# A change to a kernel

A Trainium2 kernel in Tile for eight cores. Each change is traced through the code before it is run; then its result is given, and at the end why.

## The inputs

From the reference program:

~~~python
D_MODEL = 1024
BATCH = 1
SEQ = 4096
DEPTH = 1
CHUNK = 64
MEM_LEN = 256
D_MIX = D_MODEL
HEAD_DIM = 64
SSM_WIDTH = D_MIX // 2
SSM_HEADS = SSM_WIDTH // HEAD_DIM
SSM_GROUPS = 2
SSM_STATE = 128
CONV_WIDTH = 4
CONV_DIM = SSM_WIDTH + 2 * SSM_GROUPS * SSM_STATE
SSM_IN = CONV_DIM + SSM_WIDTH + SSM_HEADS
RWKV_WIDTH = D_MIX // 4
RWKV_HEADS = RWKV_WIDTH // HEAD_DIM
DECAY_LORA = 64
AAA_LORA = 64
RWKV_IN = 4 * RWKV_WIDTH + DECAY_LORA + AAA_LORA
XATTN_WIDTH = D_MIX - SSM_WIDTH - RWKV_WIDTH
XATTN_HEADS = XATTN_WIDTH // HEAD_DIM
XATTN_IN = 2 * XATTN_WIDTH
IN_WIDTH = SSM_IN + RWKV_IN + XATTN_IN
NORM_EPS = 1e-6
LNX_EPS = 64e-5
L2_EPS = 1e-12
kernel_name = "hymba_ssd_rwkv7_memxattn_trunk"
_first_inputs = setup_float32
_narrow_inputs = setup_float32
~~~

The reference program's inputs, by name, type and shape, before any split over the cores:

~~~text
x: bfloat16 [1, 4096, 1024]
mem: bfloat16 [1, 256, 1024]
mem_norm_w: bfloat16 [1024]
w_mem_kv: bfloat16 [1024, 512]
pre_norm_w: bfloat16 [1, 1024]
w_in: bfloat16 [1, 1024, 3208]
conv_w: bfloat16 [1, 4, 1024]
conv_b: bfloat16 [1, 1024]
dt_bias: bfloat16 [1, 8]
a_log: bfloat16 [1, 8]
d_skip: bfloat16 [1, 8]
ssm_norm_w: bfloat16 [1, 512]
shift_mu: bfloat16 [1, 1152]
w0: bfloat16 [1, 256]
w2: bfloat16 [1, 64, 256]
a0: bfloat16 [1, 256]
a2: bfloat16 [1, 64, 256]
k_k: bfloat16 [1, 256]
k_a: bfloat16 [1, 256]
r_k: bfloat16 [1, 4, 64]
lnx_w: bfloat16 [1, 256]
lnx_b: bfloat16 [1, 256]
w_out: bfloat16 [1, 1024, 1024]
post_norm_w: bfloat16 [1, 1024]
~~~

## The kernel

This version passes the check below. Parts that the changes do not touch are left out, as marked.

~~~python
import numpy as np
import concourse.bass as bass
import concourse.tile as tile
from concourse import mybir
from concourse.libnrt import CoreAddress, get_dma_mask_from_physical, logical_to_physical_core_id
F32 = mybir.dt.float32
BF = mybir.dt.bfloat16
AF = mybir.ActivationFunctionType
OP = mybir.AluOpType
AX = mybir.AxisListType
T = 512
NT = 4
D = 1024
KC = 8
CX, CB, CC, CZ, CDT = 0, 512, 768, 1024, 1536
CR = 1544
CK, CV, CG, CL = CR + 256, CR + 512, CR + 768, CR + 1024
CQ = CR + 1152
CXG = CQ + 256
IN_W = 3208
GROUPS = [list(range(8))]
def input_shard_spec():
    return {}
def kernel(tc, ins, outs):
    nc = tc.nc
    V, S, G, PE, SP = nc.vector, nc.scalar, nc.gpsimd, nc.tensor, nc.sync
# ... lines 27 to 31 left out
    eye = np.eye(128, dtype=np.float32)
    si = np.arange(128)[:, None]
    ti = np.arange(128)[None, :]
    SU = (si < ti).astype(np.float32)
    U = (si <= ti).astype(np.float32)
    SL = (si > ti).astype(np.float32)
# ... lines 38 to 43 left out
    for p in range(8):
        for i in range(8):
            for j in range(8):
                tab[p, :, i * 8 + j] = 1.0 if i < j < p else 0.0
            tab[p, :, 64 + i] = 0.0 if i < p else -1e30
        tab[p, :, 72] = 1.0 if p > 0 else 0.0
    tab_d = nc.inline_tensor(tab, name="k_tab")
    class Meter:
        def __init__(self, eng, fixed, rate):
            self.eng, self.fixed, self.rate, self.t = eng, fixed, rate, 0.0
        def __getattr__(self, name):
            fn = getattr(self.eng, name)
            def call(*a, **k):
                o = k.get("out", a[0] if a else None)
                try:
                    n = 1
                    for d in o.shape[1:]:
                        n *= d
                    self.t += self.fixed + n * self.rate
                except (AttributeError, TypeError):
                    pass
                return fn(*a, **k)
            return call
    V = Meter(nc.vector, 65.0, 0.8)
    S = Meter(nc.scalar, 90.0, 0.85)
    def evac(dst, src, scale=None):
        lag = V.t - S.t
        if abs(lag) > 3000:
            V.t = S.t = 0.0
            V.t = 3000.0 if lag > 0 else 0.0
            S.t = 3000.0 if lag < 0 else 0.0
        if S.t <= V.t:
            S.activation(dst, src, AF.Copy)
        else:
            V.tensor_copy(out=dst, in_=src)
    from contextlib import ExitStack
    with ExitStack() as es:
        cp = es.enter_context(tc.sbuf_pool(name="const", bufs=1))
        wp = es.enter_context(tc.sbuf_pool(name="work", bufs=2))
        pp = es.enter_context(tc.psum_pool(name="ps", bufs=6))
        tp = es.enter_context(tc.psum_pool(name="tp", bufs=2))
        def ps():
            return pp.tile([128, 512], F32, name="ps", tag="ps")
        def tps():
            return tp.tile([128, 1024], BF, name="tps", tag="tps")
        def b1024(name):
            return wp.tile([128, D], BF, name=name, tag="b1024", bufs=5)
        def b512(name):
            return wp.tile([128, 512], BF, name=name, tag="b512", bufs=5)
        def f512(name):
            return wp.tile([128, 512], F32, name=name, tag="f512", bufs=2)
        x2 = x[0]
        def load_x(i):
            t = b1024("xrow")
            SP.dma_start(out=t[:], in_=x2[bass.ds(pid * 512 + i * 128, 128), :])
            return t
        cb = cp.tile([128, 8 * 128], BF, name="cb")
        pn = cp.tile([8, 128], BF, name="pn")
        xh = b1024("xh")
        tabt = cp.tile([128, 80], F32, name="tabt")
        cft = cp.tile([128, 256], F32, name="cft")
        xrows = [load_x(i) for i in range(NT)]
        S.dma_start(out=cb[:], in_=cbf_d[:, :])
        S.dma_start(out=pn[:], in_=ins["pre_norm_w"][0].rearrange("(n p) -> n p", p=128))
        S.preload_act_table_set("natural_log_exp_and_others")
        SP.dma_start(out=xh[0:3, :], in_=x2[bass.ds((pid * 512 + 4093) % 4096, 3), :])
        SP.dma_start(out=tabt[:], in_=tab_d[bass.ds(pid, 1), :, :].rearrange("a p f -> (a p) f"))
        ident = cb[:, 0:128]
        mask4 = cb[:, 128:384].unsqueeze(1).to_broadcast([128, 2, 256])
        sl4 = cb[:, 384:512].unsqueeze(1).to_broadcast([128, 4, 128])
        bdm = cb[:, 512:640]
        neg4 = cb[:, 640:768].unsqueeze(1).to_broadcast([128, 4, 128])
        hident = cb[:, 768:896]
        cmat = cb[:, 896:1024]
        triu = cft[:, 0:128]
        ones32 = cft[:, 128:256]
        prow = cp.tile([128, 128], BF, name="prow")
        V.memset(prow[:], 0.0)
        r0 = 0
        PR = {}
        def prow_load(names):
            nonlocal r0
            for nm, n in names:
                fl = ins[nm][:]
                while len(fl.shape) > 1:
                    fl = fl.flatten_outer_dims() if len(fl.shape) > 2 else fl.rearrange("a b -> (a b)")
                S.dma_start(out=prow[r0:r0 + n, :], in_=fl.rearrange("(n p) -> n p", p=128))
                PR[nm] = r0
                r0 += n
        prow_load([("shift_mu", 9), ("k_k", 2), ("k_a", 2), ("w0", 2), ("a0", 2), ("r_k", 2), ("conv_w", 32),
                   ("conv_b", 8), ("lnx_b", 2), ("ssm_norm_w", 4), ("mem_norm_w", 8)])
        win = ins["w_in"][0].rearrange("(c p) n -> p c n", p=128)
        wR = cp.tile([128, KC, CL - CDT], BF, name="wR", tag="W1")
        w3 = cp.tile([128, KC, 1152], BF, name="w3", tag="W3")
        wC = cp.tile([128, KC, 1024], BF, name="wC", tag="sC")
        wkv = cp.tile([128, KC, 512], BF, name="wkv", tag="sK")
        SP.dma_start(out=wR[:, :, 0:CV - CDT], in_=win[:, :, CDT:CV])
        SP.dma_start(out=w3[:, :, 0:640], in_=win[:, :, CL:IN_W])
        def bcast_row(name, n, src, eng):
            t = cp.tile([128, n], BF, name=name)
            eng.dma_start(out=t[:], in_=src.partition_broadcast(128))
            return t
        def vec(nm):
            fl = ins[nm]
            return fl[0] if len(fl.shape) == 2 else fl[:]
        w2p = cp.tile([128, 256], BF, name="w2p")
        a2p = cp.tile([128, 256], BF, name="a2p")
        G.memset(w2p[:], 0.0)
        G.memset(a2p[:], 0.0)
        SP.dma_start(out=w2p[0:64, :], in_=ins["w2"][0])
        SP.dma_start(out=a2p[64:128, :], in_=ins["a2"][0])
# ... lines 155 to 161 left out
        for i in range(2):
            mrow = cp.tile([128, D], BF, name=f"mrow{i}", tag=f"mq{i}")
# ... lines 164 to 169 left out
        postw = bcast_row("postw", 1024, vec("post_norm_w"), SP)
        def wcol(c, col, n=128):
            if col >= CL:
                return w3[:, c, col - CL:col - CL + n]
            if col >= CDT:
                return wR[:, c, col - CDT:col - CDT + n]
            if col >= CZ:
                return w3[:, c, 640 + col - CZ:640 + col - CZ + n]
            return wC[:, c, col:col + n]
        dp = cp.tile([128, 64], F32, name="dp")
        V.memset(dp[:, 40:41], 1e-6)
        V.memset(dp[:, 43:44], 1.0)
        EPS, ONE = dp[:, 40:41], dp[:, 43:44]
        def rsqrt_act(dst, src, scale, bias):
            t = wp.tile([128, 16], F32, name="rsq_t", tag="rsq_t")
            n, np_ = src.shape[-1], src.shape[0]
            S.activation(t[0:np_, 0:n], src, AF.Ln, bias=bias, scale=scale)
            S.activation(dst, t[0:np_, 0:n], AF.Exp, scale=-0.5)
        I32 = mybir.dt.int32
        def rsqrt_dve(dst, src, scale, bias):
            n = src.shape[-1]
            t = wp.tile([128, 64], F32, name="nwt", tag="nwt", bufs=3)
            v, y, w = t[:, 0:n], t[:, 16:16 + n], t[:, 32:32 + n]
            V.tensor_scalar(v, src, scale, bias, OP.mult, OP.add)
            V.tensor_scalar(w.bitcast(I32), v.bitcast(I32), 1, None, OP.arith_shift_right)
            V.tensor_scalar(y.bitcast(I32), w.bitcast(I32), -1, 0x5F3759DF, OP.mult, OP.add)
            for k in range(2):
                V.scalar_tensor_tensor(w, y, -0.5, y, OP.mult, OP.mult)
                V.tensor_tensor(w, w, v, OP.mult)
                V.scalar_tensor_tensor(dst if k == 1 else y, w, 1.5, y, OP.add, OP.mult)
        HO = 4
        hT = cp.tile([128, KC, HO + T], BF, name="hT", tag="sH")
        junk = cp.tile([128, D], BF, name="junk")
        def norm_T(src, npart, pw, dst, mask=None, dve=False):
            ss = wp.tile([128, 1], F32, name="ss", tag="ss")
            S.activation(junk[0:npart, :], src, AF.Square, accum_out=ss[0:npart, :])
            rs = wp.tile([128, 1], F32, name="rs", tag="rs")
            if dve:
                rsqrt_dve(rs[:], ss[:], 1.0 / D, 1e-6)
            else:
                rsqrt_act(rs[0:npart, :], ss[0:npart, :], 1.0 / D, EPS[0:npart, :])
            if mask is not None:
                V.tensor_tensor(rs[0:npart, :], rs[0:npart, :], mask[0:npart, :], OP.mult)
            xs = wp.tile([128, D], BF, name="xs", tag="xs", bufs=2)
            V.tensor_scalar(xs[0:npart, :], src, rs[0:npart, :], None, OP.mult)
            t = tps()
            for c in range(KC):
                PE.transpose(t[:, c * 128:c * 128 + npart], xs[0:npart, c * 128:(c + 1) * 128], ident[0:npart, 0:npart])
            V.tensor_tensor(dst, t[:].rearrange("p (c q) -> p c q", c=KC)[:, :, 0:npart],
                            pw.unsqueeze(2).to_broadcast([128, KC, npart]), OP.mult)
        ptp = tps()
        PE.transpose(ptp[:, 0:8], pn[:], ident[0:8, 0:8])
        prn = cp.tile([128, 8], F32, name="prn")
        V.tensor_copy(out=prn[:], in_=ptp[:, 0:8])
        for i in range(NT):
            norm_T(xrows[i][:], 128, prn[:], hT[:, :, HO + i * 128:HO + (i + 1) * 128])
        norm_T(xh[0:3, :], 3, prn[:], hT[:, :, 1:4], mask=tabt[:, 72:73])
        ptp = tps()
        PE.transpose(ptp[:, 0:128], prow[:], ident)
        par = cp.tile([128, 128], F32, name="par")
        V.tensor_copy(out=par[:], in_=ptp[:, 0:128])
        def P1(nm, i):
            return par[:, PR[nm] + i:PR[nm] + i + 1]
        def PN(nm, a, b):
            return par[:, PR[nm] + a:PR[nm] + b]
        mu2 = cp.tile([128, 9, 2], F32, name="mu2")
        V.tensor_scalar(mu2[:, :, 0], PN("shift_mu", 0, 9), -1.0, 1.0, OP.mult, OP.add)
        V.tensor_copy(out=mu2[:, :, 1], in_=PN("shift_mu", 0, 9))
        V.tensor_scalar(dp[:, 9:11], PN("k_k", 0, 2), -1.0, None, OP.mult)
        V.tensor_scalar(dp[:, 11:13], PN("k_a", 0, 2), 0.5, None, OP.mult)
        V.tensor_scalar(dp[:, 13:15], PN("k_a", 0, 2), -0.5, 1.0, OP.mult, OP.add)
        V.tensor_scalar(dp[:, 15:17], PN("w0", 0, 2), 0.5, None, OP.mult)
        V.tensor_scalar(dp[:, 17:19], PN("a0", 0, 2), 0.5, None, OP.mult)
        V.tensor_scalar(dp[:, 19:27], PN("conv_b", 0, 8), 0.5, None, OP.mult)
        V.tensor_scalar(dp[:, 27:29], PN("lnx_b", 0, 2), 0.5, None, OP.mult)
        def proj(col):
            p = ps()
            for c in range(KC):
                PE.matmul(p[:], lhsT=wcol(c, col), rhs=hT[:, c, HO:HO + T], start=(c == 0), stop=(c == KC - 1))
            return p
        rt = {"r0": (CR, 0), "r1": (CR + 128, 1), "k0": (CK, 2), "k1": (CK + 128, 3), "v0": (CV, 4),
              "v1": (CV + 128, 5), "g0": (CG, 6), "g1": (CG + 128, 7), "lat": (CL, 8)}
        hal = tp.tile([128, 512], F32, name="hal", tag="tps")
        halr, halc = hal[:, 0:64], hal[:, 64:128]
        halcs = cp.tile([128, 8, 4], BF, name="halcs")
        def rP(nm):
            col, f = rt[nm]
            p = proj(col)
            h = halr[:, f * 4:f * 4 + 3]
            for c in range(KC):
                PE.matmul(h, lhsT=wcol(c, col), rhs=hT[:, c, 1:4], start=(c == 0), stop=(c == KC - 1))
            A1 = b512("A1")
            A2 = wp.tile([128, 2 + T], BF, name="A2", tag="Ur", bufs=3)
            S.activation(A1[:], p[:], AF.Copy, scale=mu2[:, f, 0:1])
            S.activation(A2[:, 2:2 + T], p[:], AF.Copy, scale=mu2[:, f, 1:2])
            V.tensor_scalar(A2[:, 1:2], halr[:, f * 4 + 2:f * 4 + 3], mu2[:, f, 1:2], None, OP.mult)
            return A1, A2
        def rS(st, dst, eng=None):
            A1, A2 = st
            (eng or V).tensor_tensor(dst[:], A1[:], A2[:, 1:1 + T], OP.add)
            return dst
        KE = cp.tile([128, 4, T], BF, name="KE", tag="sY")
        NE = cp.tile([128, 4, T], BF, name="NE", tag="sE")
        kk = [KE[:, 0, :], KE[:, 1, :]]
        kb = [KE[:, 2, :], KE[:, 3, :]]
        sm = cp.tile([128, 16, 32], F32, name="sm")
        u_, au, e1, l1, dt_, dA, acs, eacs, dte, nacs, tot, a8 = [sm[:, k, :] for k in range(12)]
        etot = sm[:, 12, :]
        dAh = cp.tile([128, 2, 32], BF, name="dAh")
        def b8(t8):
            return t8.unsqueeze(1).to_broadcast([128, 4, 8])
        def v48(t):
            return t.rearrange("p (i h) -> p i h", i=4)
        def dt_mm():
            dtp = ps()
            for i in range(NT):
                for c in range(KC):
                    PE.matmul(dtp[:, i * 8:(i + 1) * 8], lhsT=hT[:, c, HO + i * 128:HO + (i + 1) * 128],
                              rhs=wcol(c, CDT, 8), start=(c == 0), stop=(c == KC - 1))
            V.tensor_tensor(v48(u_), v48(dtp[:, 0:32]), b8(dtb[:]), OP.add)
            V.scalar_tensor_tensor(au, u_, -1.0, u_, OP.mult, OP.min)
# ... lines 291 to 293 left out
            S.activation(a8[:, 0:8], alog[:], AF.Exp)
            V.tensor_scalar(a8[:, 0:8], a8[:, 0:8], -1.0, None, OP.mult)
            V.tensor_tensor(v48(dA), v48(dt_), b8(a8[:, 0:8]), OP.mult)
            V.tensor_copy(out=dAh[:, 0, :], in_=dA)
            V.tensor_tensor(dAh[:, 1, :], dA, dAh[:, 0, :], OP.subtract)
            V.tensor_tensor(dA, dAh[:, 0, :], dAh[:, 1, :], OP.add)
        def dt_cum():
            acp = ps()
            PE.matmul(acp[:, 0:32], lhsT=triu, rhs=dA, start=True, stop=True)
            PE.matmul(acp[:, 32:64], lhsT=ones32, rhs=dA, start=True, stop=True)
            V.tensor_copy(out=acs, in_=acp[:, 0:32])
            V.tensor_scalar(nacs, acp[:, 0:32], -1.0, None, OP.mult)
            V.tensor_copy(out=tot, in_=acp[:, 32:64])
            S.activation(eacs, acs, AF.Exp)
            V.tensor_tensor(dte, tot, acs, OP.subtract)
            S.activation(dte, dte, AF.Exp)
            V.tensor_tensor(dte, dte, dt_, OP.mult)
            S.activation(etot, tot, AF.Exp)
        def k_shift(f, st):
            rS(st, KE[:, 2 + f])
            sq = b512("sq")
            S.activation(sq[:], kb[f], AF.Square, scale=dp[:, 9 + f:10 + f])
            return sq
        def k_norm(f, sq):
            n2 = ps()
            PE.matmul(n2[:], lhsT=bdm, rhs=sq[:], start=True, stop=True)
            ln = f512("lnk")
            V.tensor_scalar(ln[:], n2[:], 1e-18, None, OP.max)
            S.activation(ln[:], ln[:], AF.Ln)
            ri = b512("rik")
            S.activation(ri[:], ln[:], AF.Exp, scale=-0.5)
            V.scalar_tensor_tensor(kk[f], kb[f], dp[:, 9 + f:10 + f], ri[:], OP.mult, OP.mult)
        stk0 = rP("k0")
        stk1 = rP("k1")
        sq0 = k_shift(0, stk0)
        stl = rP("lat")
        sq1 = k_shift(1, stk1)
        k_norm(0, sq0)
        dt_mm()
        str0 = rP("r0")
        k_norm(1, sq1)
        dt_cum()
        tl = cp.tile([128, T], BF, name="tl", tag="tl")
        rS(stl, tl)
        S.activation(tl[0:64, :], tl[0:64, :], AF.Tanh)
        rst = cp.tile([128, T], BF, name="rst", tag="rst")
        G.memset(rst[:], 1.0)
        G.memset(rst[:].rearrange("p (i t) -> p i t", i=NT)[:, :, 0:1], 0.0)
        EM = float(-np.exp(-0.5) * 0.5)
        Dc, km, BT, KT = [], [], [], []
        epall = cp.tile([128, 2, NT, 130], BF, name="epall", tag="ep")
        Epos = [epall[:, 0], epall[:, 1]]
        bon = cp.tile([128, 16], F32, name="bon")
        AZ = cp.tile([128, 2, NT, 2, 2, 128], BF, name="AZ")
# ... lines 348 to 350 left out
        HP = [slice(0, 64), slice(64, 128)]
        def decay(f):
            wps = ps()
            PE.matmul(wps[:], lhsT=w2p[:, f * 128:(f + 1) * 128], rhs=tl[:], start=True, stop=True)
            aps = ps()
            PE.matmul(aps[:], lhsT=a2p[:, f * 128:(f + 1) * 128], rhs=tl[:], start=True, stop=True)
            th = f512("thw")
            S.activation(th[:], wps[:], AF.Tanh, bias=dp[:, 15 + f:16 + f], scale=0.5)
            V.tensor_scalar(th[:], th[:], EM, EM, OP.mult, OP.add)
            pc = f512("pc")
            V.tensor_tensor_scan(pc[:], rst[:], th[:], 0.0, OP.mult, OP.add)
            tha = b512("tha")
            S.activation(tha[:], aps[:], AF.Tanh, bias=dp[:, 17 + f:18 + f], scale=0.5)
            en = NE[:, f, :]
            S.activation(en, pc[:], AF.Exp, scale=-1.0)
# ... lines 366 to 368 left out
            dc = cp.tile([128, NT], F32, name=f"dc{f}")
# ... lines 370 to 373 left out
            kmf = b512("kmf")
            V.tensor_scalar(kmf[:], tha[:], dp[:, 11 + f:12 + f], dp[:, 13 + f:14 + f], OP.mult, OP.add)
            bt = cp.tile([128, T], BF, name=f"bt{f}", tag=f"bt{f}")
            V.tensor_tensor(bt[:], ana[:], kk[f], OP.mult)
# ... lines 378 to 381 left out
            kmo = cp.tile([128, T], BF, name=f"km{f}", tag=f"km{f}")
            V.tensor_tensor(kmo[:], kmf[:], kb[f], OP.mult)
            km.append(kmo)
            kt = cp.tile([128, T], BF, name=f"kt{f}", tag=f"kt{f}")
            V.tensor_tensor(kt[:], kmo[:], en, OP.mult)
            BT.append(bt); KT.append(kt)
        def r_fin(f, st):
            rb = NE[:, 2 + f, :]
            rS(st, rb)
            for h in range(2):
                (V if h else G).tensor_tensor(AZ[HP[h], f, :, h, 1, :], rb[HP[h], :].rearrange("p (i t) -> p i t", i=NT),
                                              Epos[f][HP[h], :, 2:130], OP.mult)
            pr = b512("prod")
            V.scalar_tensor_tensor(pr[:], rb, P1("r_k", f), km[f][:], OP.mult, OP.mult)
            return pr
        def bonus(f, pr):
            pb = ps()
            for i in range(NT):
                for h in range(2):
                    PE.matmul(pb[:, i * 2 + h:i * 2 + h + 1], lhsT=pr[:, i * 128:(i + 1) * 128],
                              rhs=bdm[:, h * 64:h * 64 + 1], start=True, stop=True)
            V.tensor_scalar(bon[:].rearrange("p (i f h) -> p i f h", i=NT, f=2)[:, :, f, :],
                            pb[:, 0:8].rearrange("p (i h) -> p i h", i=NT), 0.5, None, OP.mult)
        vT = cp.tile([128, 2, T], BF, name="vT", tag="sV")
        def v_fin(f, st):
            rS(st, vT[:, f])
        def gate(p, dst):
            th = b512("thg")
            S.activation(th[:], p[:], AF.Tanh, scale=0.5)
            V.scalar_tensor_tensor(dst, th[:], 1.0, p[:], OP.add, OP.mult)
        rg = cp.tile([128, 2, T], BF, name="rg")
        str1 = rP("r1")
        decay(0)
        stv0 = rP("v0")
        decay(1)
        pr0 = r_fin(0, str0)
        stv1 = rP("v1")
        pr1 = r_fin(1, str1)
        v_fin(0, stv0)
        bonus(0, pr0)
        bonus(1, pr1)
        v_fin(1, stv1)
        for n in range(8):
            for c in range(KC):
                PE.matmul(halc[:, n * 4:n * 4 + 3], lhsT=wcol(c, n * 128), rhs=hT[:, c, 1:4], start=(c == 0), stop=(c == KC - 1))
        V.tensor_copy(out=halcs[:, :, 0:3], in_=halc[:, 0:32].rearrange("p (n k) -> p n k", n=8)[:, :, 0:3])
        yloc = cp.tile([128, NT, 256], BF, name="yloc")
        vtok = cp.tile([128, NT, 256], BF, name="vtok")
        QT = cp.tile([128, NT, 2, 128], BF, name="QT")
        QGt = cp.tile([128, NT, 2, 128], BF, name="QGt", tag="ep")
        GX = cp.tile([128, NT + 1, 2, 256], BF, name="GX")
        G.memset(GX[:, 0, :, 128:256], 0.0)
        for f in range(2):
            G.tensor_copy(out=GX[:, 0, f, 0:128], in_=ident)
        def zv(ap, f, h):
            return ap.rearrange("p (f k h d) -> p f k h d", f=2, k=2, h=2)[:, f, :, h, :]
        def unit(i):
            sl = slice(i * 128, (i + 1) * 128)
            t = tps()
            for f in range(2):
                PE.transpose(t[:, f * 128:(f + 1) * 128], BT[f][:, sl], ident)
                PE.transpose(t[:, 256 + f * 128:256 + (f + 1) * 128], KT[f][:, sl], ident)
                PE.transpose(t[:, 512 + f * 128:512 + (f + 1) * 128], vT[:, f, sl], ident)
            tk = wp.tile([128, 512], BF, name="tk", tag="tk", bufs=2)
            evac(tk[:], t[:, 0:512])
            V.tensor_copy(out=vtok[:, i, :], in_=t[:, 512:768])
            pv = ps()
            for f in range(2):
                PE.matmul(pv[:, f * 128:(f + 1) * 128], lhsT=vT[:, f, sl], rhs=cmat, start=True, stop=True)
            vc = wp.tile([128, 256], BF, name="vc", tag="vc", bufs=2)
            evac(vc[:], pv[:, 0:256])
# ... lines 453 to 455 left out
            for f in range(2):
                arz = AZ[:, f, i].rearrange("p h a t -> p (h a t)")
                p1 = ps()
                PE.matmul(p1[:], lhsT=BT[f][:, sl], rhs=arz, start=True, stop=True)
                m1 = wp.tile([128, 512], BF, name="m1", tag="m1", bufs=4)
                V.tensor_tensor(m1[:].rearrange("p (h q) -> p h q", h=2), p1[:].rearrange("p (h q) -> p h q", h=2), mask4, OP.mult)
                for h in range(2):
                    PE.matmul(p3[:, (f * 2 + h) * 128:(f * 2 + h + 1) * 128], lhsT=AZ[:, f, i, h, 0, :], rhs=BT[f][:, sl],
                              start=True, stop=True)
                p2 = ps()
                PE.matmul(p2[:], lhsT=KT[f][:, sl], rhs=arz, start=True, stop=True)
                m2 = wp.tile([128, 512], BF, name="m2", tag="m2", bufs=4)
                V.tensor_tensor(m2[:].rearrange("p (h q) -> p h q", h=2), p2[:].rearrange("p (h q) -> p h q", h=2), mask4, OP.mult)
                m1s.append(m1); m2s.append(m2)
                yield
            M = wp.tile([128, 4, 128], BF, name="Mc", tag="Mc", bufs=4)
            V.tensor_tensor(M[:], p3[:].rearrange("p (u t) -> p u t", u=4), sl4, OP.mult)
            MT = [m1s[u // 2][:, (u % 2) * 256:(u % 2) * 256 + 128] for u in range(4)]
            z = ps()
            for f in range(2):
                for h in range(2):
                    zf = zv(z[:], f, h)
                    PE.matmul(zf[:, 0, :], lhsT=AZ[:, f, i, h, 0, :], rhs=ident[:, h * 64:(h + 1) * 64], start=True, stop=True)
                    PE.matmul(zf[:, 1, :], lhsT=m2s[f][:, h * 256:h * 256 + 128],
                              rhs=vc[:, f * 128 + h * 64:f * 128 + (h + 1) * 64], start=True, stop=True)
            zb = wp.tile([128, 512], BF, name="zb", tag="zb", bufs=4)
            evac(zb[:], z[:])
            yield
            for lev in range(7):
                if lev < 6:
                    pmt = ps()
                    for u in range(4):
                        PE.matmul(pmt[:, u * 128:(u + 1) * 128], lhsT=M[:, u, :], rhs=MT[u], start=True, stop=True)
                    if lev < 5:
                        pm = ps()
                        for u in range(4):
                            PE.matmul(pm[:, u * 128:(u + 1) * 128], lhsT=MT[u], rhs=M[:, u, :], start=True, stop=True)
                z = ps()
                on_act = S.t < V.t - 2500
                if on_act:
                    PE.matmul(z[:], lhsT=ident, rhs=zb[:], start=True, stop=False)
                for u in range(4):
                    PE.matmul(zv(z[:], u // 2, u % 2), lhsT=MT[u], rhs=zv(zb[:], u // 2, u % 2), start=not on_act,
                              stop=(u == 3 or not on_act))
                zo = zb
                zb = wp.tile([128, 512], BF, name="zb", tag="zb", bufs=4)
                if on_act:
                    S.activation(zb[:], z[:], AF.Copy)
                else:
                    V.tensor_tensor(zb[:], z[:], zo[:], OP.add)
                if lev < 6:
                    MT2 = wp.tile([128, 4, 128], BF, name="MTc", tag="MTc", bufs=4)
                    evac(MT2[:].rearrange("p u t -> p (u t)"), pmt[:])
                    if lev < 5:
                        M2 = wp.tile([128, 4, 128], BF, name="Mc", tag="Mc", bufs=4)
                        evac(M2[:].rearrange("p u t -> p (u t)"), pm[:])
                        M = M2
                    MT = [MT2[:, u, :] for u in range(4)]
                yield
            W = [zb[:, f * 256:f * 256 + 128] for f in range(2)]
            U_ = [zb[:, f * 256 + 128:f * 256 + 256] for f in range(2)]
            pg = ps()
            for f in range(2):
                o = f * 256
                PE.matmul(pg[:, o:o + 128], lhsT=ident, rhs=ident, start=(f == 0), stop=False)
                PE.matmul(pg[:, o:o + 128], lhsT=W[f], rhs=tk[:, f * 128:(f + 1) * 128], start=False, stop=False)
                PE.matmul(pg[:, o + 128:o + 256], lhsT=tk[:, f * 128:(f + 1) * 128], rhs=U_[f], start=False, stop=False)
                PE.matmul(pg[:, o + 128:o + 256], lhsT=tk[:, 256 + f * 128:256 + (f + 1) * 128], rhs=vc[:, f * 128:(f + 1) * 128],
                          start=False, stop=(f == 1))
            gh = wp.tile([128, 4, 128], BF, name="gh", tag="gh", bufs=2)
            V.tensor_tensor(gh[:], pg[:].rearrange("p (g t) -> p g t", g=4), bdm.unsqueeze(1).to_broadcast([128, 4, 128]), OP.mult)
            pq = ps()
            for f in range(2):
                for h in range(2):
                    PE.matmul(pq[:, (f * 2 + h) * 128:(f * 2 + h + 1) * 128], lhsT=W[f], rhs=m1s[f][:, h * 256 + 128:h * 256 + 256],
                              start=True, stop=True)
            for h in range(2):
                V.tensor_tensor(QT[HP[h], i, :, :], pq[HP[h], :].rearrange("p (f h t) -> p f h t", f=2, h=2)[:, :, h, :],
# ... lines 534 to 536 left out
            for f in range(2):
                o = f * 256
                PE.matmul(pc_[:, o:o + 256], lhsT=gh[:, f * 2, :], rhs=GX[:, i, f, :], start=(f == 0), stop=False)
                PE.matmul(pc_[:, o + 128:o + 256], lhsT=ident, rhs=gh[:, f * 2 + 1, :], start=False, stop=(f == 1))
            for f in range(2):
                S.activation(GX[:, i + 1, f, :], pc_[:, f * 256:(f + 1) * 256], AF.Copy, scale=Dc[f][:, i:i + 1])
            py_ = ps()
            first = True
            for f in range(2):
                for h in range(2):
                    o = f * 128 + h * 64
                    PE.matmul(py_[:, o:o + 64], lhsT=m1s[f][:, h * 256 + 128:h * 256 + 256], rhs=U_[f][:, h * 64:(h + 1) * 64],
                              start=first, stop=False)
                    first = False
                    PE.matmul(py_[:, o:o + 64], lhsT=m2s[f][:, h * 256 + 128:h * 256 + 256],
                              rhs=vc[:, o:o + 64], start=False, stop=(f == 1 and h == 1))
            evac(yloc[:, i, :], py_[:, 0:256])
            yield
        cv = cp.tile([128, 8, T], BF, name="cv", tag="cv")
        xs2 = cp.tile([128, 2, NT, 512], BF, name="xs2", tag="sK")
        xtok, Sst = xs2[:, 0], xs2[:, 1]
        btok = cp.tile([128, NT, 256], BF, name="btok")
        dskb = cp.tile([128, 8, 64], BF, name="dskb", tag="tl")
        sx = cp.tile([128, 528], BF, name="sx", tag="rst")
        def hb8(t, i):
            return t[:, i * 8:(i + 1) * 8].unsqueeze(2).to_broadcast([128, 8, 64])
        def v88(a):
            return a.rearrange("p (h d) -> p h d", h=8)
        gath = {}
        def cP(f):
            p = proj(f * 128)
            Uc = wp.tile([128, HO + T], BF, name="Uc", tag="Uc", bufs=2)
            evac(Uc[:, HO:HO + T], p[:])
            G.tensor_copy(out=Uc[:, 1:4], in_=halcs[:, f, 0:3])
            dcv = wp.tile([128, 4, 128], BF, name="dcv", tag="dcv", bufs=2)
            cw = par[:, PR["conv_w"]:PR["conv_w"] + 32].rearrange("p (j f) -> p j f", j=4)[:, :, f]
            G.tensor_tensor(dcv[:], hident.unsqueeze(1).to_broadcast([128, 4, 128]), cw.unsqueeze(2).to_broadcast([128, 4, 128]), OP.mult)
            return Uc, dcv
        def cS(f, st):
            Uc, dcv = st
            q = ps()
            r = PR["conv_b"] + f
            PE.matmul(q[:], lhsT=prow[:], rhs=hident[:, r:r + 1].to_broadcast([128, 512]), start=True, stop=False)
            for j in range(4):
                PE.matmul(q[:], lhsT=dcv[:, j, :], rhs=Uc[:, 1 + j:1 + j + T], start=False, stop=(j == 3))
            th = b512("thc")
            S.activation(th[:], q[:], AF.Tanh)
            V.scalar_tensor_tensor(cv[:, f, :], th[:], 1.0, q[:], OP.add, OP.mult)
        def ssm_conv():
            order = [4, 5, 0, 1, 2, 3, 6, 7]
            st = cP(order[0])
            yield
            for n in range(8):
                nx = cP(order[n + 1]) if n < 7 else None
                yield
                cS(order[n], st)
                st = nx
                yield
                if n == 6:
                    for i in range(NT):
                        t = tps()
                        sl = slice(i * 128, (i + 1) * 128)
                        for f in range(6):
                            PE.transpose(t[:, f * 128:(f + 1) * 128], cv[:, f, sl], ident)
                        S.activation(xtok[:, i, :], t[:, 0:512], AF.Copy)
                        V.tensor_copy(out=btok[:, i, :], in_=t[:, 512:768])
                        yield
            G.tensor_copy(out=dskb[:], in_=dsk[:].unsqueeze(2).to_broadcast([128, 8, 64]))
            for i in range(NT):
                xw = b512("xw")
                V.tensor_tensor(v88(xw[:]), v88(xtok[:, i, :]), hb8(dte, i), OP.mult)
                p = ps()
                for g in range(2):
                    PE.matmul(p[:, g * 256:(g + 1) * 256], lhsT=btok[:, i, g * 128:(g + 1) * 128], rhs=xw[:, g * 256:(g + 1) * 256],
                              start=True, stop=True)
                if i == 0:
                    evac(Sst[:, 0, :], p[:])
                else:
                    tm = f512("stm")
                    G.tensor_tensor(v88(tm[:]), v88(Sst[:, i - 1, :]), hb8(etot, i), OP.mult)
# ... lines 617 to 619 left out
            tot2 = wp.tile([128, 16], F32, name="tot2")
# ... lines 621 to 626 left out
        zs = cp.tile([128, NT, 512], BF, name="zs", tag="sE")
        def zproj():
            for i in range(NT):
                p = ps()
                for c in range(KC):
                    PE.matmul(p[:], lhsT=hT[:, c, HO + i * 128:HO + (i + 1) * 128], rhs=wcol(c, CZ, 512), start=(c == 0), stop=(c == KC - 1))
                gate(p, zs[:, i, :])
                yield
        ydx = cp.tile([128, NT, 512], BF, name="ydx", tag="sY")
        def ssd(i):
            sl = slice(i * 128, (i + 1) * 128)
            dm = wp.tile([128, 8, 128], BF, name="dm", tag="b1024", bufs=5)
            for hg in range(2):
                p = ps()
                PE.matmul(p[:].rearrange("p (u t) -> p u t", u=4), lhsT=ident, rhs=neg4, start=True, stop=False)
                for h4 in range(4):
                    h = hg * 4 + h4
                    for k in range(2):
                        PE.matmul(p[:, h4 * 128:(h4 + 1) * 128],
                                  lhsT=dAh[:, k, i * 8 + h:i * 8 + h + 1].to_broadcast([128, 128]),
                                  rhs=cb[:, 256:384], start=False, stop=(h4 == 3 and k == 1))
                for h4 in range(4):
                    h = hg * 4 + h4
# ... lines 650 to 652 left out
            for g in range(2):
                PE.matmul(pg[:, g * 128:(g + 1) * 128], lhsT=cv[:, 4 + g, sl], rhs=cv[:, 6 + g, sl], start=True, stop=True)
            gs = wp.tile([128, 2, 128], BF, name="gs", tag="gs")
            V.tensor_copy(out=gs[:].rearrange("p g q -> p (g q)"), in_=pg[:, 0:256])
            for g in range(2):
                V.tensor_tensor(dm[:, g * 4:(g + 1) * 4, :], dm[:, g * 4:(g + 1) * 4, :],
                                gs[:, g, :].unsqueeze(1).to_broadcast([128, 4, 128]), OP.mult)
            xdt = b512("xdt")
            G.tensor_tensor(v88(xdt[:]), v88(xtok[:, i, :]), hb8(dt_, i), OP.mult)
# ... lines 662 to 665 left out
            for h in range(8):
                PE.matmul(py[:, h * 64:(h + 1) * 64], lhsT=dm[:, h, :], rhs=xdt[:, h * 64:(h + 1) * 64], start=True, stop=True)
            V.tensor_tensor(ydx[:, i, :], py[:], xd[:], OP.add)
            yield
        mT = cp.tile([128, KC, 256], BF, name="mT", tag="sB2")
        ktz = cp.tile([128, 2, 2, 256], BF, name="ktz")
        vz = cp.tile([128, 2, 4, 128], BF, name="vz")
        xg = cp.tile([128, 2, T], BF, name="xg", tag="mq0")
        qT = cp.tile([128, 2, T], BF, name="qT", tag="mq1")
        yT = cp.tile([128, KC, T], BF, name="yT", tag="sH")
        def memkv():
# ... lines 677 to 679 left out
            for i in range(2):
                norm_T(mrows[i][:], 128, PN("mem_norm_w", 0, 8), mT[:, :, i * 128:(i + 1) * 128], dve=True)
                yield
            for f in range(2):
                p = ps()
                for c in range(KC):
                    PE.matmul(p[:, 0:256], lhsT=wkv[:, c, f * 128:(f + 1) * 128], rhs=mT[:, c, :], start=(c == 0), stop=(c == KC - 1))
                V.tensor_scalar(ktz[0:64, f, 0, :], p[0:64, 0:256], 0.125, None, OP.mult)
# ... lines 688 to 697 left out
        def qgproj():
            for f in range(2):
                p = proj(CQ + f * 128)
                evac(qT[:, f, :], p[:])
                yield
            for f in range(2):
                p = proj(CXG + f * 128)
                gate(p, xg[:, f, :])
                yield
        def gproj():
            stg0 = rP("g0")
            yield
            stg1 = rP("g1")
            yield
            gate(rS(stg0, b512("gs0"), G), rg[:, 0, :])
            yield
            gate(rS(stg1, b512("gs1"), G), rg[:, 1, :])
            yield
        def xattn(i):
            sl = slice(i * 128, (i + 1) * 128)
            rsum = wp.tile([128, 4], F32, name="rsum", tag="rsum")
            nmx = wp.tile([128, 4], F32, name="nmx", tag="nmx")
            pm = wp.tile([128, 4, 256], BF, name="pmt", tag="b1024", bufs=5)
# ... lines 721 to 738 left out
            pT = wp.tile([128, 2, 4, 128], BF, name="pT", tag="b1024", bufs=5)
# ... lines 740 to 766 left out
        def drain(fill):
            for g_ in fill:
                for _ in g_:
                    pass
# ... lines 771 to 773 left out
        xm = cp.tile([128, 2, 256], BF, name="xm", tag="km1")
# ... lines 775 to 777 left out
        V.tensor_copy(out=xm[:, :, 0:128], in_=tg[:, 0:256].rearrange("p (f g) -> p f g", f=2))
        G.tensor_copy(out=xm[:, :, 128:256], in_=GX[:, NT, :, 128:256])
        gat = cp.tile([128, 8 * 1040], BF, name="gat", tag="W1")
# ... lines 781 to 789 left out
        wo = cp.tile([128, KC, D], BF, name="wo", tag="sC")
        SP.dma_start(out=wo[:], in_=ins["w_out"][0].rearrange("(c p) n -> p c n", p=128))
        xres = []
        lws = cp.tile([128, 8, 8], F32, name="lws")
        cume = cp.tile([128, NT, 8], F32, name="cume")
        Sb0 = cp.tile([128, 512], BF, name="Sb0", tag="km0")
        Sbs = [Sb0[:]] + [Sst[:, i, :] for i in range(NT - 1)]
        def ssm_prefix():
            totall_ = wp.tile([128, 8, 8], F32, name="totall")
# ... lines 799 to 826 left out
        def wo_scale():
            for c in range(4):
                G.tensor_scalar(wo[:, c, :], wo[:, c, :], P1("ssm_norm_w", c), None, OP.mult)
                yield
        ssg = cp.tile([128, NT, 2], F32, name="ssg")
        rgg = cp.tile([128, NT, 2], F32, name="rgg")
# ... lines 833 to 858 left out
        bv = cp.tile([128, NT, 256], BF, name="bv", tag="sV")
        lnw2 = cp.tile([128, 256], BF, name="lnw2")
        xpre = cp.tile([128, 8, 256], BF, name="xpre", tag="sB2")
        Xin = cp.tile([128, 256], BF, name="Xin")
# ... lines 863 to 888 left out
        def rwkv_fin(ii):
# ... lines 890 to 901 left out
            st = wp.tile([128, 2, 8], F32, name="lst", tag="lst")
# ... lines 903 to 922 left out
        recv = [nc.dram_tensor(f"recv{i}", [8, 128, D], BF, kind="Internal") for i in range(NT)]
        fins = {}
        def outp(i):
            sl = slice(i * 128, (i + 1) * 128)
            pos = [ps(), ps()]
            ss = wp.tile([128, 2], F32, name="ssf", tag="ssf")
            s1 = wp.tile([128, 2], F32, name="s1f", tag="s1f")
# ... lines 930 to 945 left out
        def chain(*gs):
            for g_ in gs:
                yield from g_
# ... lines 949 to 971 left out
~~~

## The check

Each version is built for the chip and then run in the instruction-level simulator with its race detector on. The run must end, and the outputs must be finite and agree with the reference within bounds. A version can fail by a data race, a semaphore race, a deadlock, NaN or inf, wrong values, a read of memory that it has not written, or a refusal by the build. The simulator fills memory that was never written with NaN and refuses most reads of bytes that still belong to an earlier tile. Tile gives a tile its slot at its first write; tiles of one tag take their slots in the order in which the code first writes them, while other ready work may be reordered; a deadlock over slots is found when the kernel is built. The race detector takes semaphore waits and drains, with what follows from them, as order. Queue order serves between TensorE's matmuls and transposes, except in the row-tile case below; on another engine it does not order a compute instruction's write after an earlier compute instruction's read, whatever the distance. It also counts as data races, when nothing orders them, two engines on one PSUM bank and 32-partition quadrant, reads included; two matmuls from different row tiles of one tiling mode into one bank and quadrant; and two Pool instructions in which different Q7 cores both read or both write the same 16 partitions, the cores being counted from each operand's start partition. A wait on an engine's compute instruction covers its earlier compute instructions. Most reads of SBUF or PSUM bytes last written under another tensor's name are refused, padding included.

## Change 1, to the kernel above

~~~diff
--- before.py
+++ after.py
@@ -121,17 +121,16 @@
         V.memset(prow[:], 0.0)
         r0 = 0
         PR = {}
-        def prow_load(names):
-            nonlocal r0
+        def prow_load(names, eng):
+            nonlocal r0, prow
             for nm, n in names:
                 fl = ins[nm][:]
                 while len(fl.shape) > 1:
                     fl = fl.flatten_outer_dims() if len(fl.shape) > 2 else fl.rearrange("a b -> (a b)")
-                S.dma_start(out=prow[r0:r0 + n, :], in_=fl.rearrange("(n p) -> n p", p=128))
+                eng.dma_start(out=prow[r0 % 128:r0 % 128 + n, :], in_=fl.rearrange("(n p) -> n p", p=128))
                 PR[nm] = r0
                 r0 += n
-        prow_load([("shift_mu", 9), ("k_k", 2), ("k_a", 2), ("w0", 2), ("a0", 2), ("r_k", 2), ("conv_w", 32),
-                   ("conv_b", 8), ("lnx_b", 2), ("ssm_norm_w", 4), ("mem_norm_w", 8)])
+        prow_load([("shift_mu", 9), ("k_k", 2), ("k_a", 2), ("w0", 2), ("a0", 2), ("r_k", 2)], S)
         win = ins["w_in"][0].rearrange("(c p) n -> p c n", p=128)
         wR = cp.tile([128, KC, CL - CDT], BF, name="wR", tag="W1")
         w3 = cp.tile([128, KC, 1152], BF, name="w3", tag="W3")
@@ -139,6 +138,11 @@
         wkv = cp.tile([128, KC, 512], BF, name="wkv", tag="sK")
         SP.dma_start(out=wR[:, :, 0:CV - CDT], in_=win[:, :, CDT:CV])
         SP.dma_start(out=w3[:, :, 0:640], in_=win[:, :, CL:IN_W])
+        prow1 = prow
+        prow = prow2 = cp.tile([128, 128], BF, name="prow2")
+        V.memset(prow2[:], 0.0)
+        r0 = 128
+        prow_load([("conv_w", 32), ("conv_b", 8), ("lnx_b", 2), ("ssm_norm_w", 4), ("mem_norm_w", 8)], G)
         def bcast_row(name, n, src, eng):
             t = cp.tile([128, n], BF, name=name)
             eng.dma_start(out=t[:], in_=src.partition_broadcast(128))
@@ -200,9 +204,14 @@
         HO = 4
         hT = cp.tile([128, KC, HO + T], BF, name="hT", tag="sH")
         junk = cp.tile([128, D], BF, name="junk")
-        def norm_T(src, npart, pw, dst, mask=None, dve=False):
+        def norm_T(src, npart, pw, dst, mask=None, dve=False, sq_dve=False):
+            if sq_dve:
+                junk2 = wp.tile([128, D], BF, name="junk2", tag="xs", bufs=2)
             ss = wp.tile([128, 1], F32, name="ss", tag="ss")
-            S.activation(junk[0:npart, :], src, AF.Square, accum_out=ss[0:npart, :])
+            if sq_dve:
+                V.scalar_tensor_tensor(junk2[0:npart, :], src, 1.0, src, OP.mult, OP.mult, accum_out=ss[0:npart, :])
+            else:
+                S.activation(junk[0:npart, :], src, AF.Square, accum_out=ss[0:npart, :])
             rs = wp.tile([128, 1], F32, name="rs", tag="rs")
             if dve:
                 rsqrt_dve(rs[:], ss[:], 1.0 / D, 1e-6)
@@ -222,12 +231,12 @@
         prn = cp.tile([128, 8], F32, name="prn")
         V.tensor_copy(out=prn[:], in_=ptp[:, 0:8])
         for i in range(NT):
-            norm_T(xrows[i][:], 128, prn[:], hT[:, :, HO + i * 128:HO + (i + 1) * 128])
+            norm_T(xrows[i][:], 128, prn[:], hT[:, :, HO + i * 128:HO + (i + 1) * 128], sq_dve=(i == 0))
         norm_T(xh[0:3, :], 3, prn[:], hT[:, :, 1:4], mask=tabt[:, 72:73])
         ptp = tps()
-        PE.transpose(ptp[:, 0:128], prow[:], ident)
-        par = cp.tile([128, 128], F32, name="par")
-        V.tensor_copy(out=par[:], in_=ptp[:, 0:128])
+        PE.transpose(ptp[:, 0:32], prow1[0:32, :], ident[0:32, 0:32])
+        par = cp.tile([128, 192], F32, name="par")
+        V.tensor_copy(out=par[:, 0:32], in_=ptp[:, 0:32])
         def P1(nm, i):
             return par[:, PR[nm] + i:PR[nm] + i + 1]
         def PN(nm, a, b):
@@ -240,8 +249,11 @@
         V.tensor_scalar(dp[:, 13:15], PN("k_a", 0, 2), -0.5, 1.0, OP.mult, OP.add)
         V.tensor_scalar(dp[:, 15:17], PN("w0", 0, 2), 0.5, None, OP.mult)
         V.tensor_scalar(dp[:, 17:19], PN("a0", 0, 2), 0.5, None, OP.mult)
-        V.tensor_scalar(dp[:, 19:27], PN("conv_b", 0, 8), 0.5, None, OP.mult)
-        V.tensor_scalar(dp[:, 27:29], PN("lnx_b", 0, 2), 0.5, None, OP.mult)
+        def params2():
+            ptp2 = tps()
+            PE.transpose(ptp2[:, 0:64], prow2[0:64, :], ident[0:64, 0:64])
+            V.tensor_copy(out=par[:, 128:192], in_=ptp2[:, 0:64])
+            V.tensor_scalar(dp[:, 27:29], PN("lnx_b", 0, 2), 0.5, None, OP.mult)
         def proj(col):
             p = ps()
             for c in range(KC):
@@ -249,20 +261,30 @@
             return p
         rt = {"r0": (CR, 0), "r1": (CR + 128, 1), "k0": (CK, 2), "k1": (CK + 128, 3), "v0": (CV, 4),
               "v1": (CV + 128, 5), "g0": (CG, 6), "g1": (CG + 128, 7), "lat": (CL, 8)}
-        hal = tp.tile([128, 512], F32, name="hal", tag="tps")
-        halr, halc = hal[:, 0:64], hal[:, 64:128]
         halcs = cp.tile([128, 8, 4], BF, name="halcs")
+        halrs = cp.tile([128, 9], BF, name="halrs")
+        def halos(names, convs=()):
+            hal = ps()
+            fs = [rt[nm][1] for nm in names]
+            for nm in names:
+                col, f = rt[nm]
+                for c in range(KC):
+                    PE.matmul(hal[:, f * 4:f * 4 + 3], lhsT=wcol(c, col), rhs=hT[:, c, 1:4], start=(c == 0), stop=(c == KC - 1))
+            for n in convs:
+                for c in range(KC):
+                    PE.matmul(hal[:, 64 + n * 4:64 + n * 4 + 3], lhsT=wcol(c, n * 128), rhs=hT[:, c, 1:4], start=(c == 0), stop=(c == KC - 1))
+            for f in fs:
+                V.tensor_scalar(halrs[:, f:f + 1], hal[:, f * 4 + 2:f * 4 + 3], mu2[:, f, 1:2], None, OP.mult)
+            if convs:
+                V.tensor_copy(out=halcs[:, :, 0:3], in_=hal[:, 64:96].rearrange("p (n k) -> p n k", n=8)[:, :, 0:3])
         def rP(nm):
             col, f = rt[nm]
             p = proj(col)
-            h = halr[:, f * 4:f * 4 + 3]
-            for c in range(KC):
-                PE.matmul(h, lhsT=wcol(c, col), rhs=hT[:, c, 1:4], start=(c == 0), stop=(c == KC - 1))
             A1 = b512("A1")
             A2 = wp.tile([128, 2 + T], BF, name="A2", tag="Ur", bufs=3)
             S.activation(A1[:], p[:], AF.Copy, scale=mu2[:, f, 0:1])
             S.activation(A2[:, 2:2 + T], p[:], AF.Copy, scale=mu2[:, f, 1:2])
-            V.tensor_scalar(A2[:, 1:2], halr[:, f * 4 + 2:f * 4 + 3], mu2[:, f, 1:2], None, OP.mult)
+            G.tensor_copy(out=A2[:, 1:2], in_=halrs[:, f:f + 1])
             return A1, A2
         def rS(st, dst, eng=None):
             A1, A2 = st
@@ -323,8 +345,10 @@
             ri = b512("rik")
             S.activation(ri[:], ln[:], AF.Exp, scale=-0.5)
             V.scalar_tensor_tensor(kk[f], kb[f], dp[:, 9 + f:10 + f], ri[:], OP.mult, OP.mult)
+        halos(["k0", "k1", "r0", "r1"])
         stk0 = rP("k0")
         stk1 = rP("k1")
+        halos(["lat", "v0", "v1", "g0", "g1"])
         sq0 = k_shift(0, stk0)
         stl = rP("lat")
         sq1 = k_shift(1, stk1)
@@ -418,13 +442,11 @@
         stv1 = rP("v1")
         pr1 = r_fin(1, str1)
         v_fin(0, stv0)
+        halos([], range(8))
+        params2()
         bonus(0, pr0)
         bonus(1, pr1)
         v_fin(1, stv1)
-        for n in range(8):
-            for c in range(KC):
-                PE.matmul(halc[:, n * 4:n * 4 + 3], lhsT=wcol(c, n * 128), rhs=hT[:, c, 1:4], start=(c == 0), stop=(c == KC - 1))
-        V.tensor_copy(out=halcs[:, :, 0:3], in_=halc[:, 0:32].rearrange("p (n k) -> p n k", n=8)[:, :, 0:3])
         yloc = cp.tile([128, NT, 256], BF, name="yloc")
         vtok = cp.tile([128, NT, 256], BF, name="vtok")
         QT = cp.tile([128, NT, 2, 128], BF, name="QT")
@@ -575,8 +597,8 @@
         def cS(f, st):
             Uc, dcv = st
             q = ps()
-            r = PR["conv_b"] + f
-            PE.matmul(q[:], lhsT=prow[:], rhs=hident[:, r:r + 1].to_broadcast([128, 512]), start=True, stop=False)
+            r = PR["conv_b"] - 128 + f
+            PE.matmul(q[:], lhsT=prow2[:], rhs=hident[:, r:r + 1].to_broadcast([128, 512]), start=True, stop=False)
             for j in range(4):
                 PE.matmul(q[:], lhsT=dcv[:, j, :], rhs=Uc[:, 1 + j:1 + j + T], start=False, stop=(j == 3))
             th = b512("thc")
~~~

### Trace

1. Hunks in order.
 - `prow_load` takes an engine, writes rows `r0 % 128`, and loads six names through S.
 - A second tile `prow2` (const pool, 256 bytes per partition) is zeroed by V and filled through G with five names from `r0 = 128`.
 - `norm_T` gains `sq_dve`: `junk2` on tag "xs" (2 slots), with the sum of squares on V. It is used for i == 0.
 - `par` grows to 192 columns. Columns 0:32 come from `prow1[0:32]`; columns 128:192 come later, in `params2`, through a "tps" tile.
 - The write to `dp[:, 19:27]` is dropped, and `dp[:, 27:29]` moves into `params2`.
 - `hal` moves from one long-lived "tps" bank to a fresh "ps" bank per `halos` call. New `halrs` is [128, 9] bf16.
 - `rP` loses its eight halo matmuls, and a G copy writes `A2[:, 1:2]`.
 - Three `halos` calls and one `params2` call are placed; the old conv halo loop goes.
 - `cS` uses `prow2` and `r = PR["conv_b"] - 128 + f`.

2. Parameter rows. First call: shift_mu 0..8, k_k 9, k_a 11, w0 13, a0 15, r_k 17..18, ending with r0 = 19. Second call: conv_w 128..159, conv_b 160..167, lnx_b 168..169, ssm_norm_w 170..173, mem_norm_w 174..181. The destination rows of `prow2` are 0:32, 32:40, 40:42, 42:46 and 46:54. No slice crosses 128. `prow_load` reads `prow` at call time, so the rebinding `prow = prow2 = ...` sends the second batch to the new tile, and `prow1` keeps the old one. `nonlocal prow` names a local of the enclosing kernel, so it is legal.

3. Could `prow2` share the slot of `prow`, the const pool having bufs=1? `bcast_row` creates several tiles through the one variable `t`, told apart only by `name=`. Those are broadcast parameters, such as `postw`, and the explicit name serves as the tag. `prow2` therefore has its own slot.

4. First transpose: `PE.transpose(ptp[:, 0:32], prow1[0:32, :], ident[0:32, 0:32])`. The input is [32, 128], the identity [32, 32] and the output [128, 32], bf16 to a bf16 tile. Rows 19..31 are read, and the memset of all 128 rows wrote them. The PSUM run is 32 two-byte elements, an even length at an aligned start, so the paired writes of a 2-byte transpose, which the Trainium skill describes on its PSUM page, land in place. The 64-wide one is the same. Both operands start at partition 0, hence row tile position 0, and each output is a fresh tile with slot waits. No pair of row tiles at different positions writes this bank.

5. Which columns of `par` are never written? Columns 32:128. Group-one indices end at 18. Group-two indices run 128..181, inside 128:192, and rows 54..63 of `prow2` are zeros.

6. Does anything read group two before `params2`? The printed users are `cw` in `cP` (G), `P1("ssm_norm_w", c)` in `wo_scale`, `PN("mem_norm_w", 0, 8)` in `memkv`, and lnx_b inside `params2`. `cP`, `memkv` and `wo_scale` are all defined after the `params2()` line in straight-line code, so they are called after it, and Tile records write before read. The view for `cw` is `par[:, 128:160]` as j=4, f=8, the same layout as before.

7. Is `dp[:, 19:27]` still read? `cS` adds the bias by matmul and its Tanh carries no bias; no printed line reads those columns. Readers in left-out lines are not visible.

8. `cS`: r = 160 - 128 + f = 32..39. The rhs column `hident[:, r]` has one half-valued entry at row r, and `prow2[r]` is the conv_b row f, so q receives half of conv_b. All 128 rows of `prow2` are used as K; rows 54..127 hold memset zeros, so no NaN enters.

9. `sq_dve`: `V.scalar_tensor_tensor(junk2..., src, 1.0, src, OP.mult, OP.mult, accum_out=ss...)`. Both tensor inputs are the same SBUF tile, so they start in one quadrant. The accumulator target is fp32 [128, 1]. Does the accumulator add, or fold with op1? The Trainium skill does not say for this instruction; ScalarE's is a sum. If it multiplied, the row norm would collapse and values would be wrong. The argument is given without a reduce operator and the form is the natural sum of squares, so a small doubt remains.
 Slots of "xs": `junk2` takes slot 0 and has no reader, so it frees after the V write. `xs` of i=0 takes slot 1. i=1 takes slot 0 and i=2 slot 1 after the transposes. No cycle.

10. `halos` banks. The first call runs four groups of eight matmuls at columns 8:11, 12:15, 0:3 and 4:7 of one bank. Each group ends before the next starts; a later start clears bits only, so finished data stays. V reads columns f*4+2 after all groups: f=2 reads column 10, f=0 column 2. Both are written. The second call covers f = 8, 4, 5, 6, 7; its last column is 34. The conv call covers 64..94, and the copy takes 0:3 of each four, so columns 67, 71 and so on are skipped. `range(8)` is truthy and the default `()` is not.

11. PE and V on the `hal` bank: the V reads follow all PE writes of that tile, and Tile serializes same-bank pairs. Slots: six "ps" tiles. `hal` needs PE then V, and V depends on no later PE write. The second `hal` waits for v and g weights, whose loads are in left-out lines before it. It may stall but forms no loop. The removed long-lived `hal` frees a "tps" bank, so `params2` and `unit` have more room. The total is still 6 + 2 banks.

12. `halrs` coverage: k0, k1, r0 and r1 come before `rP("k0")`. lat, v0, v1, g0 and g1 come before `rP("lat")`; `rP` for v and g comes later. All nine columns are written by V before the G read. `halcs` is written before `cP` reads it.

13. `G.tensor_copy(out=A2[:, 1:2], in_=halrs[:, f:f + 1])`: SBUF to SBUF, so GpSimd may do it. S writes columns 2:514 and G column 1; the bytes are disjoint. Readers take 1:513. Column 0 is unread. All starts are at partition 0, so each Q7 core keeps its own 16 partitions.
 "Ur" slots: k0, k1, lat; r0 after `k_shift(0)`; r1 and v0 after k1 and lat are read; v1 follows `r_fin(0)`. G meets `r_fin(0)`'s AZ product before v1's copy in code order, so nothing waits backwards. For g0 and g1, the G adds follow their copies.

14. DMAs on G: the memset of `prow2` on V comes first under a tracked dependency, and GpSimd may issue plain copies. Growth is 256 + 256 bytes plus the small `halrs`; the full total includes unseen tiles and cannot be formed.

15. Weighing: no printed line yields an unwritten read, a shared bank or a slot cycle. The riskiest new access is `cw` and `mem_norm_w` from `par[:, 128:192]`, closed by `params2()` standing before every consumer's call. The remaining doubts are the accumulator's operator and unseen readers of `dp[:, 19:27]`. The forecast is that the version will pass.

Verdict before the run: it passes the check (chance of passing: 84 in 100).

### Result

The version passed the check.

## Why change 1 passed

A near version deadlocked:

~~~text
concourse.bass_interp.DeadlockException: Deadlock detected!
Tile junk2_187 (needed by I-189, InstTensorScalarPtr from kernel.py::65) is waiting for a slot of tag 'b1024' of pool 'work' (bufs=5); all of that tag's slots are held by xh_115, xrow_118, xrow_120, xrow_122, xrow_124.
Tile gat_1992 (needed by I-1994, InstRemoteDMABroadcastHostgenTriggerAnt from kernel.py::805) is waiting for a slot of tag 'W1' of pool 'const' (bufs=1); all of that tag's slots are held by wR_139.
Tile wo_2002 (needed by I-2003, InstDMACopy from kernel.py::813) is waiting for a slot of tag 'sC' of pool 'const' (bufs=1); all of that tag's slots are held by wC_141.
[cut]
~~~

From that version to this one:

~~~diff
--- before.py
+++ after.py
@@ -207,5 +207,5 @@
         def norm_T(src, npart, pw, dst, mask=None, dve=False, sq_dve=False):
             if sq_dve:
-                junk2 = b1024("junk2")
+                junk2 = wp.tile([128, D], BF, name="junk2", tag="xs", bufs=2)
             ss = wp.tile([128, 1], F32, name="ss", tag="ss")
             if sq_dve:
~~~

The place where this change could most easily break is the scratch tile for the new sum of squares on VectorE. In this version it is `junk2 = wp.tile([128, D], BF, name="junk2", tag="xs", bufs=2)`.

The near version wrote `junk2 = b1024("junk2")`. That tag has five slots. By the time `norm_T` runs for i == 0, all five are filled by DMA: `xh` and the four `xrows`. The message lists exactly these holders: xh_115, xrow_118, xrow_120, xrow_122, xrow_124. The write to `junk2` is the V instruction that produces `ss` for the first row. That row's own `xrow` is an input of the same instruction and of the later `V.tensor_scalar(xs[0:npart, :], src, ...)`, so its slot cannot be released first. In the printed code the other rows and `xh` are read by later calls. Their `ss`, `rs` and `xs` tiles are first written after row 0's, because tiles of one tag are first written in code order, so those calls cannot finish first and release a slot. The waits on `gat` and `wo` are likely consequences.

On tag "xs" the only other tenant in the printed code is `xs` itself. There `junk2` is the first tile of the tag, has no reader, and is released after its one write. `xs` of row 0 takes the other slot. `xs` of row 1 waits only for that write, and each later one for the transposes of the row two before it.

On a chip. No chip run of this version is shown, and a pass in the simulator leaves that open.

The trace in hindsight. The forecast was right. Step 9 decided it: it followed the "xs" slots and found that `junk2` takes slot 0, which is the point where the near version hung, and that it has no reader and frees after its write. It did not count what "b1024" would have held.

Step 13's order on "Ur" holds when recounted: with three slots in order k0, k1, lat, r0, r1, v0, v1, the fifth tile r1 follows k1, the sixth, v0, follows lat, and v1 takes r0's slot after `r_fin(0)`.

Step 9's doubt about the accumulator's operator was a guess; the pass settles that it sums in the simulator. Step 7 left unseen readers of `dp[:, 19:27]` open; the pass shows no harmful one. Step 3 inferred the tag from the name.

To carry over. When a change adds a scratch tile to a tag with a fixed number of slots, count the tiles already holding slots at its first write, and check whether any of them can be released before the instruction that needs the new one.
